# A change to a kernel

A Trainium2 kernel in raw Bass. Each change is traced through the code before it is run; then its result is given, and at the end why.

## The inputs

From the reference program:

~~~python
D_MODEL = 1024
BATCH = 1
SEQ = 256
DEPTH = 1
DEC_BATCH = 1
DEC_SEQ = 1024
PAST_LEN = 256
GRID_W = 64
EPS = 1e-6
D_FOURIER = 256
N_FOURIER_GROUPS = 4
D_FOURIER_GROUP = D_FOURIER // N_FOURIER_GROUPS
D_CONV = 256
CONV_WIDTH = 31
D_MLSTM = 512
N_HEADS_M = 4
HEAD_DIM_M = D_MLSTM // N_HEADS_M
N_DIRS = 2
CHUNK = 128
N_GATES = 2 * N_DIRS * N_HEADS_M
D_MIX = D_FOURIER + D_CONV + D_MLSTM
D_IN_PROJ = D_FOURIER + 2 * D_CONV + 4 * D_MLSTM + N_GATES
N_EXPERTS = 16
N_EXPERT_GROUPS = 4
EXPERTS_PER_GROUP = N_EXPERTS // N_EXPERT_GROUPS
TOP_K = 2
D_EXPERT = 256
N_MOD = 6
kernel_name = 'hybrid_fnet_conformer_mlstm_moe_diffusion_step'
~~~

The reference program's inputs, by name, type and shape:

~~~text
x_prompt: float32 [1, 256, 1024]
x_sample: float32 [1, 1024, 1024]
state_C: float32 [1, 1, 2, 4, 128, 128]
state_n: float32 [1, 1, 2, 4, 128]
state_m: float32 [1, 1, 2, 4]
c: float32 [1, 1024]
c_ctx: float32 [1024]
w_ada: float32 [1, 1024, 6144]
b_ada: float32 [1, 6144]
norm1_g: float32 [1, 1024]
norm2_g: float32 [1, 1024]
w_in: float32 [1, 1024, 2832]
w_fnet: float32 [1, 256, 256]
w_dw: float32 [1, 31, 256]
b_dw: float32 [1, 256]
conv_ln_g: float32 [1, 256]
conv_ln_b: float32 [1, 256]
w_pw: float32 [1, 256, 256]
b_gate: float32 [1, 16]
g_mh: float32 [1, 512]
w_out: float32 [1, 1024, 1024]
w_router: float32 [1024, 16]
b_router: float32 [16]
w_exp_gate: float32 [1, 16, 1024, 256]
w_exp_up: float32 [1, 16, 1024, 256]
w_exp_down: float32 [1, 16, 256, 1024]
final_g: float32 [1024]
~~~

## The kernel

This version passes the check below. Parts that the changes do not touch are left out, as marked.

~~~python
import numpy as np
import concourse.bass as bass
from concourse import mybir
from contextlib import ExitStack
F32 = mybir.dt.float32
F32R = mybir.dt.float32r
I32 = mybir.dt.int32
BF16 = mybir.dt.bfloat16
U32 = mybir.dt.uint32
ALU = mybir.AluOpType
ACT = mybir.ActivationFunctionType
AX = mybir.AxisListType
P = 128
D = 1024
KD = D // P
TP, TS = 256, 1024
T = TP + TS
NT = T // P
PT_TILES = TP // P
HT = T // 2
# ... lines 21 to 23 left out
NE, NGRP, EPG = 16, 4, 4
# ... lines 25 to 47 left out
def program(nc, a, o):
    ctx = ExitStack()
    def sbuf(name, shape, dt=F32):
        return ctx.enter_context(nc.sbuf_tensor(name, shape, dt))
    def sem(name):
        return ctx.enter_context(nc.semaphore(name))
# ... lines 54 to 62 left out
    RA = sbuf("RA", [P, 8 * T])
    RS = sbuf("RS", [P, 4 * D])
    with nc.sbuf_tensor("slot_parts", [P, NSLOT * T], F32R) as slot_parts:
        aTl = slot_parts[:, 19 * D:19 * D + 2 * FE].rearrange("p (b j t) -> p b j t", b=2, j=2)
    RB = sbuf("RB", [P, NSLOT * T])
# ... lines 68 to 74 left out
    RC = sbuf("RC", [P, NT * NH * (HD + 1)])
# ... lines 76 to 78 left out
    RW = sbuf("RW", [P, 4 * D])
    RE = sbuf("RE", [P, 3 * T])
    rows1_ = sbuf("rows1", [P, P])
    rows2_ = sbuf("rows2", [P, P])
    rows1, rows2 = rows1_[0:NROWS1, :], rows2_[0:ADA_FIRST, :]
    part = (rows1_, rows2_)
    gsum4 = sbuf("gsum4", [P, NE])
    gsel = gsum4[:, 0:2]
    ident = sbuf("ident", [P, P])
    colv = sbuf("colv", [P, NROWS1])
    bada = sbuf("bada", [P, ADA_FIRST])
    mod = sbuf("mod", [P, 2, ADA_FIRST])
    silc = sbuf("silc", [P, KD, 2])
    sc1 = sbuf("sc1", [P, 2, KD])
    gvec = sbuf("gvec", [ROWG, 3])
    ss = sbuf("ss", [P, 4, NT])
    mhalf = sbuf("mhalf", [P, NT])
    onesd = sbuf("onesd", [P, P])
    maskf = sbuf("maskf", [P, P])
    maskb = sbuf("maskb", [P, P])
    gcol = sbuf("gcol", [P, 4, NT, 2, NH])
    dec = sbuf("dec", [P, 2, NH, NT])
    small = sbuf("small", [ROWG, 4, NT])
    dens = sbuf("dens", [P, 4, NH])
    hss = sbuf("hss", [P, 3, NT, NH])
    uprompt = sbuf("uprompt", [P, 2, TP + 2 * PAD])
# ... lines 105 to 137 left out
    psum = ctx.enter_context(nc.psum_tensor("psum", [P, 8, 512], F32))
# ... lines 139 to 181 left out
    ones1 = sbuf("ones1", [P, 1])
# ... lines 183 to 196 left out
    g2row = RC[:, 4 * D:5 * D]
    A2 = RW[:, 0:2 * D].rearrange("p (s c) -> p s c", s=2)
    B2 = RW[:, 2 * D:4 * D].rearrange("p (s c) -> p s c", s=2)
    rb = (NSLOT + 10) * HT
    ga1 = RB[:, rb:rb + 2 * D].rearrange("p (s c) -> p s c", s=2)
    ga2 = RB[:, rb + 2 * D:rb + 4 * D].rearrange("p (s c) -> p s c", s=2)
    fg = RB[:, rb + 4 * D:rb + 5 * D]
    NX = 2
    xr = RB[:, 10 * HT:10 * HT + NX * D].rearrange("p (b c) -> p b c", b=NX)
    x1 = RA[:, 5 * D:7 * D].rearrange("p (b c) -> p b c", b=2)
    h2 = RE[:, 0:2 * D].rearrange("p (b c) -> p b c", b=2)
    h2T = [RB[:, GT * HT:GT * HT + D].rearrange("p (k t) -> p k t", k=KD),
           RB[:, (NSLOT + GT) * HT:(NSLOT + GT) * HT + D].rearrange("p (k t) -> p k t", k=KD)]
    wr = sbuf("wr", [P, KD, 2 * NE])
    tabf = uprompt[:, :, :].rearrange("p a b -> p (a b)")
    upper = tabf[:, 0:P]
    NTAB = 37 + NE + NE + P
    CONSTB = tabf[:, P:P + NTAB]
    b128 = CONSTB[:, 0:37]
    mod3 = CONSTB[:, 37:37 + NE]
    brow = CONSTB[:, 37 + NE:37 + 2 * NE]
# ... lines 218 to 223 stand in the diff
    wslot, ofprompt = maskf[:, 0:NBLK], maskf[:, NBLK:2 * NBLK]
    idxU = maskb[:, NBLK:2 * NBLK + 1].bitcast(U32)
    idxc = sbuf("idxc", [P, 2, 1], U32)
    eidI = sbuf("eidI", [P, NBLK], I32)
    offI = sbuf("offI", [P, NBLK], I32)
    endI = sbuf("endI", [P, NE], I32)
    listI = sbuf("listI", [P, NE], I32)
    trip = sbuf("trip", [P, 1], I32)
    tripm = sbuf("tripm", [P, 2], I32)
    WE = KD * 2 * FE + 2 * D
    WPART = 3
    wexp = RB[:, 0:3 * WE]
    xg = RW[:, 0:2 * D].rearrange("p (b c) -> p b c", b=2)
    xT = RW[:, 2 * D:4 * D].rearrange("p (b k t) -> p b k t", b=2, k=KD)
    mb = 3 * WE
    act_g = RB[:, mb:mb + 2 * FE].rearrange("p (b f) -> p b f", b=2)
    act_a = RB[:, mb + 2 * FE:mb + 4 * FE].rearrange("p (b f) -> p b f", b=2)
    assert mb + 4 * FE <= 19 * D and 19 * D + 2 * FE <= rb + 2 * D
    G_U = SK * 2 * FE
    D_U = KD * 2 * FE
    SPLIT0 = 2 * NCH + HK + NT - 1 + 2 + NT - MORE
    yb = RE[:, 0:2 * D].rearrange("p (b c) -> p b c", b=2)
    gmix, gmix_last = RC[:, 4 * D:5 * D], RE[:, 2 * D:3 * D]
    token = RE[:, 2 * D:2 * D + T]
    rowid = maskf[:, 2 * NBLK:3 * NBLK]
    yparts = esplit[:, 1, :, G_U:G_U + LATE * D].rearrange("p v (b c) -> p v b c", b=LATE)
    SUM_BANK = (4, 6, 2, 0)
    xacc = RB[:, 0:NT * D].rearrange("p (t c) -> p t c", t=NT)
    sqb = RB[:, 10 * D:12 * D].rearrange("p (b c) -> p b c", b=2)
    outb = RB[:, 12 * D:15 * D].rearrange("p (b c) -> p b c", b=3)
    h2_dram = nc.dram_tensor("h2_scratch", (T, D), F32, kind="Internal").ap()
    acc_dram = nc.dram_tensor("acc_scratch", (T + P, D), F32, kind="Internal").ap()
    modrow_dram = nc.dram_tensor("modrow_scratch", (2, 32 * P), F32, kind="Internal").ap()
    mrow_ok = sem("mrow_ok")
    mrow_out = sem("mrow_out")
    tab_in = sem("tab_in")
    tab_ok = sem("tab_ok")
    wo_in = sem("wo_in")
    rows_b = sem("rows_b")
    o_ps = sem("o_ps")
    x1_ok = sem("x1_ok")
    h2_ok = sem("h2_ok")
# ... lines 266 to 271 stand in the diff
    sig_ok = sem("sig_ok")
    rstep = sem("rstep")
    pos_ps = sem("pos_ps")
    onehot = sem("onehot")
    tok_ps = sem("tok_ps")
    route_ok = sem("route_ok")
    w_full = sem("w_full")
    idx_ok = sem("idx_ok")
    xg_full = [sem("xg_full0"), sem("xg_full1")]
    xt_ps = sem("xt_ps")
    xt_ok = sem("xt_ok")
    xl_ok = sem("xl_ok")
    ah_ok = sem("ah_ok")
    gu_ps = sem("gu_ps")
    sg_ok = sem("sg_ok")
    a_ok = sem("a_ok")
    at_ps = sem("at_ps")
    at_ok = sem("at_ok")
    dn_ps = sem("dn_ps")
    yb_ok = sem("yb_ok")
    half_ps = sem("half_ps")
    idxs_ok = sem("idxs_ok")
# ... lines 294 to 316 left out
    ss_ok = sem("ss_ok")
    rstd_ok = sem("rstd_ok")
# ... lines 319 to 398 left out
        last = n == NU - 1
# ... lines 400 to 431 left out
    NTE = NT * NE
    score, selv, rank, hot1, hot2, taken, tmp16, cum = (scratch(NTE) for _ in range(8))
# ... lines 434 to 437 left out
    free0 = 10 * HT + NX * D
# ... lines 439 to 450 left out
    first_hot = 2 * D + 3 * NTE
    hot12 = RE[:, first_hot:first_hot + 2 * NTE].rearrange("p (j t e) -> p t j e", j=2, e=NE)
# ... lines 453 to 468 left out
    def _(sp):
# ... lines 470 to 477 left out
        for h in range(2):
# ... lines 479 to 511 left out
            if h == 1:
                sp.wait_ge(gout, GOUT_ALL)
                for d in range(2):
                    sp.dma_start(gm_dram[d], rowG[32 * d:32 * d + NH, :]).then_inc(gm_out, 16)
                    sp.dma_start(dec_dram[d], small[32 * d:32 * d + NH, 3, :]).then_inc(gm_out, 16)
                    sp.dma_start(o[4][0, 0, d:d + 1, :].rearrange("a h -> h a"), small[32 * d:32 * d + NH, 2, 0:1],
                                 allow_slow_non_contiguous=True).then_inc(out_done, 16)
# ... lines 519 to 549 left out
        for b in range(3):
            sp.dma_start(modrow_dram[:, MROWS[b][2] * P:MROWS[b][3] * P], modrow(b)).then_inc(mrow_out, 16)
# ... lines 552 to 554 left out
        sp.dma_start(wr[:, :, :], a["w_router"]).then_inc(tab_in, 16)
        sp.wait_ge(gtr_ps, 4)
        sp.wait_ge(mrow_out, 48)
        for d in range(2):
            sp.dma_start(Cst[:, 2 + d, :, 0:HD], a["state_C"][d].rearrange("h d e -> d h e")).then_inc(st_in, 16)
            sp.dma_start(Cst[:, 2 + d, :, HD:E1], a["state_n"][d].rearrange("h (d a) -> d h a", a=1),
                         allow_slow_non_contiguous=True).then_inc(st_in, 16)
        for n in range(2, NU):
            sp.wait_ge(e_ok, n - 1)
            load_maxima(n)
            if n == 2:
                sp.wait_ge(pw_ps, 2)
                sp.wait_ge(fn_ok, JOINED)
                for k in range(4):
                    sp.dma_start(wout(k), a["w_out"][k]).then_inc(wo_in, 16)
        for c in range(2):
            last = max(n for n in range(NU) if UNITS[n][0] == c)
            sp.wait_ge(c_ok, NH * (last + 1))
            sp.dma_start(o[2][0, 0, c].rearrange("h d e -> d h e"), Cst[:, c, :, 0:HD]).then_inc(out_done, 16)
            sp.dma_start(o[3][0, 0, c].rearrange("h (d a) -> d h a", a=1), Cst[:, c, :, HD:E1],
                         allow_slow_non_contiguous=True).then_inc(out_done, 16)
        sp.wait_ge(u_ps, NU)
        for k in range(4, KD):
            sp.dma_start(wout(k), a["w_out"][k]).then_inc(wo_in, 16)
        sp.dma_start(g2row, a["norm2_g"].partition_broadcast(P)).then_inc(rows_b, 16)
        sp.wait_ge(mrow_out, 48)
        for q in range(2):
            sp.dma_start(A2[:, q], modrow_dram[q, 2 * D:3 * D].partition_broadcast(P)).then_inc(rows_b, 16)
# ... lines 583 to 593 stand in the diff
            load_x(t)
        for t in range(NT):
            if t + NX < NT:
                sp.wait_ge(x1_ok, 2 * (t + 1))
                load_x(t + NX)
            if t < NT - 1:
                store_h2(t)
        WP = WE // WPART
        def load_expert(r, src, came):
            if came is not None:
                sp.wait_ge(w_full, came)
            for q in range(WPART):
                sp.dma_start(wexp[:, r * WE + q * WP:r * WE + (q + 1) * WP], src[:, q * WP:(q + 1) * WP]).then_inc(w_full, 16)
# ... lines 607 to 612 stand in the diff
        load_expert(0, a["w_exp"][0], None)
        sp.wait_ge(mix_ok, NH * NT)
        for q in range(2):
            sp.dma_start(ga2[:, q], modrow_dram[q, 3 * D:4 * D].partition_broadcast(P)).then_inc(rows_b, 16)
        sp.dma_start(fg, a["final_g"].partition_broadcast(P)).then_inc(rows_b, 16)
        sp.wait_ge(route_ok, 4)
        sp.wait_ge(xg_full[0], 16)
        sp.wait_ge(xg_full[1], 16)
        def listed(n):
            e = sp.value_load(listI[0:1, n], min_val=0, max_val=NE - 1)
            return a["w_exp"][bass.ds(e, 1)].rearrange("a p n -> (a p) n")
        load_expert(2, listed(slice(2, 3)), 16 * WPART * 2)
        with sp.Fori(1, NE // 3) as i:
            for r in range(3):
                done = sp.value_load(endI[0:1, bass.ds(i * 3 + (r - 3), 1)], min_val=1, max_val=NBLK)
                src = listed(bass.ds(i * 3 + r, 1))
                sp.wait_ge(w_full, i * (48 * WPART) + 16 * WPART * r)
                sp.wait_ge(gu_ps, done)
                sp.wait_ge(wlo_ok, done * 3 + SPLIT0)
                load_expert(r, src, None)
        done = sp.value_load(endI[0:1, NE - 4:NE - 3], min_val=1, max_val=NBLK)
# ... lines 634 to 654 left out
    def _(gp):
# ... lines 656 to 663 left out
        nc.gpsimd.memset(onesd[:, :], 1.0 / 256).then_inc(const_ok, 1)
# ... lines 665 to 672 left out
        for q, t in enumerate(INPUT_ORDER):
            gp.wait_ge(ss_ok, q + 1)
            nc.gpsimd.tensor_scalar(ss[:, 1, t:t + 1], ss[:, 0, t:t + 1], 1.0 / D, EPS, ALU.mult, ALU.add)\
                .then_inc(rstd_ok, 1)
            gp.wait_ge(rstd_ok, 2 * q + 1)
            nc.gpsimd.tensor_tensor(ss[:, 2, t:t + 1], ss[:, 1, t:t + 1], mhalf[:, 0:1], ALU.pow)\
                .then_inc(rstd_ok, 1)
# ... lines 680 to 700 left out
        for n, (c, d, t) in enumerate(UNITS):
# ... lines 702 to 704 left out
            nc.gpsimd.tensor_tensor(Hd[:, d, t].rearrange("p (h e) -> p h e", h=NH), numb[:, :, 0:HD],
                                    dens[:, 2, :].unsqueeze(2).broadcast_to([P, NH, HD]), ALU.mult).then_inc(h_ok, 1)
# ... lines 707 to 712 left out
        nc.gpsimd.memset(onesd[:, :], 1.0).then_inc(const_ok, 1)
# ... lines 714 to 718 left out
        def root(n, col):
            gp.wait_ge(ss_ok, n)
            nc.gpsimd.tensor_scalar(ss[:, 1, col:col + 1], ss[:, 0, col:col + 1], 1.0 / D, EPS, ALU.mult, ALU.add).then_inc(rstd_ok, 1)
            gp.wait_ge(rstd_ok, 2 * n - 1)
            nc.gpsimd.tensor_tensor(ss[:, 2, col:col + 1], ss[:, 1, col:col + 1], mhalf[:, 0:1], ALU.pow).then_inc(rstd_ok, 1)
# ... lines 724 to 747 left out
        nc.gpsimd.tensor_copy(idxsc[:, 0], idxS[:, 0:1]).then_inc(idxs_ok, 1)
        pairs = gp.value_load(tripm[0:1, 1:2], min_val=1, max_val=NBLK // 2 - 3)
        def refill(i, j):
            gp.wait_ge(xt_ps, i * 2 + (j + 1))
            gp.wait_ge(idx_ok, i * 2 + (3 + j))
            gp.wait_ge(xg_full[1 - j], i * 16 + 16 * (j + 1))
            col = i * 2 + (3 + j)
            nc.gpsimd.tensor_copy(idxc[:, 1 - j], idxU[:, col:col + 1] if isinstance(col, int) else idxU[:, bass.ds(col, 1)])\
              .then_inc(idx_ok, 1)
            fetch(j)
        for j in range(2):
            refill(0, j)
        for j in range(2):
            refill(1, j)
            add_rows(j, j, slice(j + 1, j + 2))
        with gp.Fori(0, pairs) as i:
            for j in range(2):
                refill(i + 2, j)
                add_rows(j, i * 2 + (2 + j), bass.ds(i * 2 + (3 + j), 1))
        for j in range(3 - LATE):
            add_rows(j % 2, pairs * 2 + (2 + j), bass.ds(pairs * 2 + (3 + j), 1))
        for t in range(NT):
# ... lines 770 to 782 stand in the diff
            act.wait_ge(lpart_ps, t + 1)
            nc.scalar.activation(part[t % 2][:, :], psum[:, 6 if t < BATCH else 7, 256:256 + P], ACT.Copy).then_inc(lpart_ok, 1)
        def final_square(t):
            if t in HELD:
                act.wait_ge(o_ps, O_ALL + t + 1)
            else:
                act.wait_ge(x1_ok, SUMS[t])
            if t >= 2:
                act.wait_ge(ss_ok, 2 * NT + t - 1)
            nc.scalar.activation(sqb[:, t % 2].rearrange("p (b c) -> p b c", b=2), final_rows(t), ACT.Square,
                                 accum_out=ss[:, 0, t:t + 1]).then_inc(ss_ok, 1)
        def row_high(b, written):
            act.wait_ge(yb_ok, written)
            nc.scalar.activation(yparts[:, 0, b], yb[:, (b + LATE - 1) % 2], ACT.Copy).then_inc(yhi_ok, 1)
        act.dma_start(rows1[:, :], a["rows1"]).then_inc(rows_in, 16)
        act.dma_start(rows2[:, :], a["rows2"]).then_inc(rows_in, 16)
        act.dma_start(possel[:, :, :], a["possel"]).then_inc(pos_in, 16)
        act.dma_start(postab[:, :], a["postab"]).then_inc(pos_in, 16)
        act.dma_start(gvec[:, :], a["gvec"]).then_inc(pos_in, 16)
        act.dma_start(poscol[:, :], a["poscol"]).then_inc(x_in[NT - 1], 16)
        act.wait_ge(cols_ok, 1)
# ... lines 804 to 808 left out
        def squares_of_input(t):
# ... lines 810 to 813 left out
            nc.scalar.activation(xntile(t), xtile(t), ACT.Square, accum_out=ss[:, 0, t:t + 1]).then_inc(ss_ok, 1)
# ... lines 815 to 953 left out
        def squares(h):
# ... lines 955 to 957 left out
            for j in range(2):
                nc.scalar.activation(sq[h][:, j], PT[:, h, CA + j], ACT.Square).then_inc(sq_ok, 1)
# ... lines 960 to 1024 left out
        for n, (c, d, t) in enumerate(UNITS):
# ... lines 1026 to 1035 left out
            for q in due(n, 1):
                ft = DONE[q][1]
                act.wait_ge(hsum_ok, q + 1)
                for hd in range(NH):
                    nc.scalar.activation(Hd[:, 1, ft, hd * HD:(hd + 1) * HD], Hd[:, 0, ft, hd * HD:(hd + 1) * HD], ACT.Square,
                                         accum_out=hss[:, 0, ft, hd:hd + 1]).then_inc(hsq_ok, 1)
        def mix_high(t):
            h, cols = tile_cols(t)
            act.wait_ge(half_ps, t if t <= MORE else t + 1)
            nc.scalar.activation(mixp[:, 0], PT[:, h, 0:HK, cols], ACT.Copy).then_inc(whi_ok, 1)
        def heads_high(t):
            h, cols = tile_cols(t)
            if t == MORE:
                act.wait_ge(mod_ok, 6 + 2)
                act.wait_ge(h2_ok, 2 * PT_TILES)
                for k in range(2):
                    nc.scalar.activation(heads_hi[:, k], wout(HK + k), ACT.Copy).then_inc(whi_ok, 1)
            act.wait_ge(mix_ok, NH * t + 2)
            nc.scalar.activation(headp[:, t % 2, 0], PT[:, h, QQ:QQ + 2, cols], ACT.Copy).then_inc(whi_ok, 1)
        act.wait_ge(fn_ok, JOINED)
        act.wait_ge(hn_ok, NT)
        act.wait_ge(wo_in, 16 * HK)
        mix_high(1)
# ... lines 1059 to 1068 stand in the diff
            if t + 2 < NT:
# ... lines 1070 to 1078 stand in the diff
        xbanks = psum[:, 4:6, :].rearrange("p b c -> p (b c)")
        def x_chan(r, n):
            act.wait_ge(xt_ps, n)
            nc.scalar.activation(xT[:, r, SK:KD].rearrange("p k t -> p (k t)"), xbanks[:, SK * P:D], ACT.Copy)
            nc.scalar.activation(xTh[:, r].rearrange("p k t -> p (k t)"), xbanks[:, 0:SK * P], ACT.Copy).then_inc(xt_ok, 1)
        def a_high(r, n):
            act.wait_ge(at_ps, n)
            nc.scalar.activation(aTh[:, r].rearrange("p j t -> p (j t)"), psum[:, 6, 0:2 * P], ACT.Copy).then_inc(ah_ok, 1)
        def gate_high(r, blk, read):
            need = act.value_load(eidI[0:1, blk], min_val=16 * WPART, max_val=16 * WPART * NE)
            off = act.value_load(offI[0:1, blk], min_val=0, max_val=2 * WE)
            act.wait_ge(w_full, need)
            if read is not None:
                act.wait_ge(gu_ps, read)
            nc.scalar.activation(esplit[:, r, 0, 0:G_U], wexp[:, bass.ds(off, G_U)], ACT.Copy).then_inc(whi_ok, 1)
        def down_high(r, blk, read):
            need = act.value_load(eidI[0:1, blk], min_val=16 * WPART, max_val=16 * WPART * NE)
            off = act.value_load(offI[0:1, blk], min_val=0, max_val=2 * WE)
            act.wait_ge(w_full, need)
            if read is not None:
                act.wait_ge(dn_ps, read)
# ... lines 1100 to 1139 left out
    def _(pe):
# ... lines 1141 to 1170 left out
        def warm(n, bank=1):
# ... lines 1172 to 1273 left out
        def mm(out, lhsT, rhs, start=True, stop=True, **kw_):
            return nc.tensor.matmul(out, lhsT, rhs, start=start, stop=stop, **kw_)
# ... lines 1276 to 1278 left out
        for h in range(2):
            for g in range(2):
                for j in range(2):
                    last = mm(psum[:, 4 + 2 * h + g, 0:GW], onesd[:, :], PT[:, h, CA + j, g * GW:(g + 1) * GW], j == 0, j == 1)
# ... lines 1283 to 1285 left out
        for j in range(2):
            for v in range(2):
                last = mm(psum[:, 4 + j, v * NG:(v + 1) * NG], bdcs[:, v * P:(v + 1) * P], wf[:, j, :])
# ... lines 1289 to 1296 left out
        def variance(h):
            pe.wait_ge(sq_ok, 2 * (h + 1))
            for g in range(2):
                for j in range(2):
                    last = mm(psum[:, VAR_BANK[h] + g, 0:GW], onesd[:, :], sq[h][:, j, g * GW:(g + 1) * GW], j == 0, j == 1)
# ... lines 1302 to 1309 left out
        for v in range(2):
            for j in range(2):
                last = mm(psum[:, 2, v * NG:(v + 1) * NG], fold_p[:, v, j, :], wfc[:, j, v, :], j == 0, j == 1)
        last.then_inc(ab_ps, 1)
        pe.wait_ge(var_ok, 2)
        for j in range(2):
            last = mm(psum[0:2, 0, 0:NG], mirror[:, 0, j, 0:Q4 + 1:Q4], wfc[:, j, 0, :], j == 0, j == 1)
        last.then_inc(ab_ps, 1)
        for g in range(4):
            for i in range(2):
                for j in range(2):
                    last = mm(psum[:, 4 + g, i * NG:(i + 1) * NG], fold[:, g, j, i * P:(i + 1) * P], wfc[:, j, g // 2, :], j == 0, j == 1)
# ... lines 1322 to 1325 left out
        for jo in range(2):
            out, c = psum[:, 1, jo * (P + 1):(jo + 1) * (P + 1)], slice(jo * P, (jo + 1) * P)
            mm(out, ABp[:, 0, c], ctp[:, 0:P + 1], True, False)
            mm(out, ABx[:, c], ctpx, False, True)
        for jo in range(2):
            last = mm(psum[:, 1, 2 * (P + 1) + jo * (P - 1):2 * (P + 1) + (jo + 1) * (P - 1)], ABp[:, 1, jo * P:(jo + 1) * P], ctp[:, P + 1:2 * P])
        last.then_inc(yt_ps, 1)
        pe.wait_ge(ab_ok, AB_X + 2)
        for jo in range(2):
            for i in range(2):
                last = mm(psum[:, 2 + jo, 0:Q4], AB[:, 1, i, jo * P:(jo + 1) * P], ctso[:, 0, i, :], i == 0, i == 1)
        last.then_inc(yt_ps, 1)
        pe.wait_ge(ab_ok, AB_X + 3)
        for jo in range(2):
            for i in range(2):
                mm(psum[:, 4 + jo, 0:Q4 + 1], AB[:, 0, i, jo * P:(jo + 1) * P], ctse[:, i, :], i == 0, False)
            last = mm(psum[:, 4 + jo, 0:Q4 + 1], ABx[:, jo * P:(jo + 1) * P], ctsx, False, True)
        last.then_inc(yt_ps, 1)
        pe.wait_ge(ab_ok, AB_ALL)
        for jo in range(2):
            for g in range(2):
                for i in range(2):
                    last = mm(psum[:, 6 + jo, g * Q4:(g + 1) * Q4], AB[:, 2 + g, i, jo * P:(jo + 1) * P], ctso[:, 1 + g, i, :], i == 0, i == 1)
        last.then_inc(yt_ps, 1)
        def pointwise(h):
            pe.wait_ge(z_ok, 2 * (h + 1))
            for jo in range(2):
                for g in range(2):
                    for j in range(2):
                        last = mm(psum[:, 4 * h + 2 * jo + g, 0:GW], wpw[:, j, jo * P:(jo + 1) * P], PT[:, h, CA + j, g * GW:(g + 1) * GW],
# ... lines 1356 to 1365 left out
        def scores(n):
# ... lines 1367 to 1370 left out
            for hd in range(NH):
                last = mm(psum[:, 0, hd * P:(hd + 1) * P], PT[:, h, KK + hd, cols], PT[:, h, QQ + hd, cols])
# ... lines 1373 to 1380 left out
        for n, (c, d, t) in enumerate(UNITS):
# ... lines 1382 to 1390 left out
            for hd in range(NH):
                last = mm(psum[:, 4 + hd // 2, (hd % 2) * E1:(hd % 2 + 1) * E1], PT[:, h, QQ + hd, cols], Cst[:, c, hd])
# ... lines 1393 to 1395 left out
            pe.wait_ge(st_ok, n + 1)
            if n >= 1:
                pe.wait_ge(num_ok, n)
            for hd in range(NH):
                last = mm(psum[:, 2 + hd // 2, (hd % 2) * E1:(hd % 2 + 1) * E1], St[:, n % 2, hd], vaug[:, t, hd])
            last.then_inc(intra_ps, 1)
            pe.wait_ge(kw_ok, NH * (n + 1))
            if n >= 1:
                pe.wait_ge(c_ok, NH * n)
            for hd in range(NH):
                last = mm(psum[:, 6 + hd // 2, (hd % 2) * E1:(hd % 2 + 1) * E1], kw[:, n % 2, hd], vaug[:, t, hd])
            last.then_inc(u_ps, 1)
        def heads_back(t):
            pe.wait_ge(hn_ok, TILE_Q[t] + 1)
            if t >= 1:
                pe.wait_ge(mix_ok, NH * t)
            for hd in range(NH):
                last = nc.tensor.transpose(psum[:, 7, hd * P:(hd + 1) * P], Hd[:, 1, t, hd * HD:(hd + 1) * HD], ident[:, :])
            last.then_inc(htr_ps, 1)
        def route(t):
            if t >= 1:
# ... lines 1417 to 1423 stand in the diff
                    last.then_inc(h2tr_ps, 1)
        def part_logits(t):
            pe.wait_ge(h2T_ok, t + 1)
            if t == BATCH:
                pe.wait_ge(mix_ok, NH * NT)
            for k in range(KD):
                if k == 4 and t == NT - 1:
                    pe.wait_ge(h2T_ok, NT + 1)
                g = 32 * (k % 4)
                last = mm(psum[g:g + 32, 6 if t < BATCH else 7, 256:256 + P], wr[:, k], h2T[t % 2][:, k], k < 4, k >= 4)
            last.then_inc(lpart_ps, 1)
        def logits(t):
            pe.wait_ge(lpart_ok, t + 1)
            mm(psum[:, 6 if t < BATCH else 7, t * NE:(t + 1) * NE], part[t % 2][:, :], gsum4[:, :]).then_inc(lg_ps, 1)
        MIX = (0, 1, 2, 3, QQ, QQ + 1, QQ + 2, QQ + 3)
        pe.wait_ge(c_ok, NH * NU)
        pe.wait_ge(wo_in, 16 * 4)
        def positions_of(t0, t1, out):
            e = slice(t0 * NE, t1 * NE)
            mm(out, upper, taken[:, e], True, False)
            return mm(out, onesd[:, :], cum[:, e], False, True)
        for t in range(NT):
            h, cols = tile_cols(t)
            if t >= 2:
                pe.wait_ge(x1_ok, 2 * t - 3)
            for g, k in [(g, k) for g in range(2) for k in range(KD)] if t == NT - 1 else [(None, k) for k in range(KD)]:
# ... lines 1450 to 1470 left out
                    parts = mixp[:, 0, k], mixp[:, 1, k], wout_hi[:, k], wout_lo[:, k]
                elif HK <= k < HK + 2 and t >= MORE:
                    parts = headp[:, t % 2, 0, k - HK], headp[:, t % 2, 1, k - HK], heads_hi[:, k - HK], heads_lo[:, k - HK]
                else:
                    parts = None
                for half in range(2) if g is None else (g,):
                    out, c = psum[:, 2 * (t % 2) + half, :], slice(half * 512, (half + 1) * 512)
                    if parts:
                        mm(out, parts[0], parts[2][:, c], k == 0, False)
                        mm(out, parts[0], parts[3][:, c], False, False)
                    else:
                        last = mm(out, PT[:, h, MIX[k], cols], wout(k)[:, c], k == 0, k == KD - 1)
                if parts:
                    for half in range(2) if g is None else (g,):
                        last = mm(psum[:, 2 * (t % 2) + half, :], parts[1], parts[2][:, half * 512:(half + 1) * 512], False, False)
                if (k == HK - 1 or (k == HK + 1 and t == MORE - 1)) and g is None:
                    last.then_inc(half_ps, 1)
                if k == KD - 1:
                    last.then_inc(o_ps, 1)
            if t + 2 < NT:
                heads_back(t + 2)
            if t >= 1:
# ... lines 1493 to 1498 stand in the diff
        logits(NT - 1)
        warm(FILL[1])
        pe.wait_ge(onehot, 2)
        positions_of(BATCH, NT, psum[:, 0, 0:(NT - BATCH) * NE])
        mm(psum[:, 1, 0:NE], onesd[:, :], total).then_inc(pos_ps, 1)
        def per_slot(rhs, bank, n, ready):
            pe.wait_ge(onehot, ready)
            for q in range(N2):
                last = mm(psum[:, bank, 0:n * NBLK], offhot(q), rhs[:, q], q == 0, q == N2 - 1)
            last.then_inc(tok_ps, 1)
        pe.wait_ge(x1_ok, X1_ALL)
        warm(FILL[2], 3)
        per_slot(blkhot, 2, 2, 3)
        warm(FILL[3], 3)
        pe.wait_ge(route_ok, 3)
        pairs = pe.value_load(trip[0:1, 0:1], min_val=1, max_val=NBLK // 2 - 1)
        def x_trans(r, full, read):
            pe.wait_ge(xg_full[r], full)
            if read is not None:
                pe.wait_ge(xt_ok, read)
                pe.wait_ge(xl_ok, read)
# ... lines 1520 to 1522 left out
        def gate_up(r, blk, have, split):
# ... lines 1524 to 1527 left out
            for k in range(SK, KD):
                mm(psum[:, r, :], xT[:, r, k], wexp[:, bass.ds(off + k * 2 * FE, 2 * FE)], k == SK, False)
            pe.wait_ge(xl_ok, have)
            pe.wait_ge(wlo_ok, split)
            for k in range(SK):
                for xp, v in ((xTh, 0), (xTl, 0), (xTh, 1)):
                    last = mm(psum[:, r, :], xp[:, r, k], esplit[:, r, v, k * 2 * FE:(k + 1) * 2 * FE], False,
# ... lines 1535 to 1542 left out
        def down(r, n, split, bank=2):
# ... lines 1544 to 1548 left out
            for g in range(2):
                for j in range(2):
                    c = G_U + j * D + g * 512
                    for ap, v in ((aTh, 0), (aTl, 0), (aTh, 1)):
                        last = mm(psum[:, bank + g, :], ap[:, r, j], esplit[:, r, v, c:c + 512], j == 0 and ap is aTh and v == 0,
# ... lines 1554 to 1567 left out
        def held_rows(t):
            pe.wait_ge(x_in[t], 64 if t == NT - 1 else 48)
            for g in range(2):
                mm(summed_rows(t)[:, g], ident[:, :], xacc[:, t, g * 512:(g + 1) * 512], True, False)
        def late_rows(t, b):
            for v in range(2):
                for g in range(2):
                    last = mm(summed_rows(t)[:, g], owner[:, b, t * P:(t + 1) * P], yparts[:, v, b, g * 512:(g + 1) * 512],
# ... lines 1576 to 1588 left out
        for t in range(NT):
            if t >= 4:
                pe.wait_ge(o_ok, t - 3) if t - 4 in HELD else pe.wait_ge(x1_ok, SUMS[t - 4])
# ... lines 1592 to 1598 left out
    def _(dve):
        nc.vector.memset(psum[:, 2:4, :], 0.0).then_inc(wcol_ok, 1)
        dve.wait_ge(ident_ok, 2)
        nc.vector.tensor_reduce(gsum4[:, :], ident[:, :].rearrange("p (j q) -> p q j", j=4)[:, 0:NE, :], AX.X, ALU.add).then_inc(wcol_ok, 1)
# ... lines 1603 to 1619 left out
        def norm(t):
            dve.wait_ge(rstd_ok, 2 * (INPUT_ORDER.index(t) + 1))
            nc.vector.tensor_scalar(xntile(t), xtile(t), ss[:, 2, t:t + 1], None, ALU.mult).then_inc(xn_ok, 1)
# ... lines 1623 to 1626 left out
        def modulation(i):
# ... lines 1628 to 1631 left out
            g1 = colv[:, C_G1 + 4 * i:C_G1 + 4 * i + 4].unsqueeze(1).broadcast_to([P, 2, 4])
            nc.vector.tensor_tensor(mod[:, :, k], cols[:, :, k], bada[:, k].unsqueeze(1).broadcast_to([P, 2, 4]), ALU.add).then_inc(mod_ok, 1)
            nc.vector.tensor_tensor(mod[:, :, kc], cols[:, :, kc], bada[:, kc].unsqueeze(1).broadcast_to([P, 2, 4]), ALU.add).then_inc(mod_ok, 1)
# ... lines 1635 to 1675 left out
        per = lambda ap, r, c0, c1: ap[r, c0 // P:c1 // P].unsqueeze(2).broadcast_to([NH, (c1 - c0) // P, P])
# ... lines 1677 to 1832 left out
        for h in range(2):
            dve.wait_ge(rst_ok, 3 + h)
            x = PT[:, h, CA:CA + 2]
            nc.vector.tensor_tensor(x, x, sq[h][:, 1].unsqueeze(1).broadcast_to([P, 2, HT]), ALU.mult).then_inc(scl_ok, 1)
        dve.wait_ge(gcol_ok, 8)
        nc.vector.tensor_scalar(gcol[:, 2], gcol[:, 2], SCALE, None, ALU.mult).then_inc(wcol_ok, 1)
        def decay_logs(n):
# ... lines 1840 to 1843 left out
            mask = (maskf if d == 0 else maskb)[:, :].unsqueeze(1).broadcast_to([P, NH, P])
# ... lines 1845 to 1873 left out
        for n, (c, d, t) in enumerate(UNITS):
# ... lines 1875 to 1899 left out
            for q in due(n, 3):
                ft = DONE[q][1]
                dve.wait_ge(hrs_ok, 2 * (q + 1))
                nc.vector.tensor_tensor(Hd[:, 1, ft].rearrange("p (h e) -> p h e", h=NH),
                                        Hd[:, 0, ft].rearrange("p (h e) -> p h e", h=NH),
                                        hss[:, 2, ft].unsqueeze(2).broadcast_to([P, NH, HD]), ALU.mult).then_inc(hn_ok, 1)
# ... lines 1906 to 1932 left out
        four = lambda w: w.rearrange("p (n i j) -> p n i j", i=EPG, j=EPG)
        grp = lambda ap: ap.rearrange("p (n j) -> p n j", j=EPG)
        def ranks(dst, vals, gt, eq):
            n = vals.shape[1] // EPG
            gt, eq = gt[:, 0:n * EPG * EPG], eq[:, 0:n * EPG * EPG]
            other = grp(vals).unsqueeze(2).broadcast_to([P, n, EPG, EPG])
            self_ = vals.rearrange("p (n i) -> p n i", i=EPG).unsqueeze(3).broadcast_to([P, n, EPG, EPG])
            then(nc.vector.tensor_tensor(four(gt), other, self_, ALU.is_gt))
            then(nc.vector.tensor_tensor(four(eq), other, self_, ALU.is_equal))
            then(nc.vector.tensor_tensor(four(eq), four(eq), ties.unsqueeze(1).broadcast_to([P, n, EPG, EPG]), ALU.mult))
            then(nc.vector.tensor_tensor(four(gt), four(gt), four(eq), ALU.add))
            then(nc.vector.tensor_reduce(dst, grp(gt), AX.X, ALU.add))
        def choose(t0, t1, gt, eq):
            n, e, g = t1 - t0, slice(t0 * NE, t1 * NE), slice(t0 * NGRP, t1 * NGRP)
            then(nc.vector.tensor_tensor(te(selv[:, e]), te(score[:, e]), brow.unsqueeze(1).broadcast_to([P, n, NE]), ALU.add))
            ranks(rank[:, e], selv[:, e], gt, eq)
            then(nc.vector.scalar_tensor_tensor(hot2[:, e], rank[:, e], 2.0, selv[:, e], ALU.is_lt, ALU.mult))
            then(nc.vector.tensor_reduce(gsum[:, g], grp(hot2[:, e]), AX.X, ALU.add))
            ranks(grank[:, g], gsum[:, g], gt, eq)
            then(nc.vector.tensor_scalar(gbest[:, g], grank[:, g], 0.0, None, ALU.is_equal))
            gb4 = gbest[:, g].unsqueeze(2).broadcast_to([P, n * NGRP, EPG])
# ... lines 1954 to 1959 left out
        def slots_in(t0, t1, position, prod, hot):
# ... lines 1961 to 1963 left out
            then(nc.vector.tensor_tensor(pr, hot12[:, t0:t1], te(position).unsqueeze(2).broadcast_to([P, t1 - t0, 2, NE]), ALU.mult))
            then(nc.vector.tensor_reduce(place_in[:, q].rearrange("p (t j) -> p t j", j=2), pr, AX.X, ALU.add))
            then(nc.vector.tensor_tensor(passed[:, 0:n], place_in[:, q].unsqueeze(2).broadcast_to([P, n, NT - 1]),
                                         b128[:, 1:NT].unsqueeze(1).broadcast_to([P, n, NT - 1]), ALU.is_ge))
            then(nc.vector.tensor_reduce(full_of[:, q], passed[:, 0:n], AX.X, ALU.add))
            then(nc.vector.scalar_tensor_tensor(offs[:, q], full_of[:, q], -float(P), place_in[:, q], ALU.mult, ALU.add))
            then(nc.vector.tensor_tensor(hot, offs[:, q].unsqueeze(2).broadcast_to([P, n, P]), iota.unsqueeze(1).broadcast_to([P, n, P]),
# ... lines 1971 to 1973 left out
        for i in range(1, EPG):
# ... lines 1975 to 1980 left out
        for q in range(2):
            nc.vector.scalar_tensor_tensor(A2[:, q], A2[:, q], 1.0, g2row, ALU.add, ALU.mult).then_inc(mod_ok, 1)
        def normed(t):
            q = 0 if t < PT_TILES else 1
            dve.wait_ge(rstd_ok, 2 * (NT + t + 1))
            if t == 0:
                dve.wait_ge(mod_ok, 6 + 2)
            if t >= 2:
                dve.wait_ge(h2tr_ps, t - 1)
            n = 2 * t
            for c in halves(t):
                nc.vector.scalar_tensor_tensor(h2[:, t % 2, c], x1[:, t % 2, c], ss[:, 2, t:t + 1], A2[:, q, c], ALU.mult, ALU.mult)\
                  .then_inc(h2_ok, 1)
                dve.wait_ge(h2_ok, n + 1)
                nc.vector.tensor_tensor(h2[:, t % 2, c], h2[:, t % 2, c], B2[:, q, c], ALU.add).then_inc(h2_ok, 1)
                n += 2
        def halves(t):
            return (slice(0, D),) if t < NT - 1 else (slice(0, 512), slice(512, D))
        for t in range(NT):
            q = 0 if t < PT_TILES else 1
            if t == 0:
                dve.wait_ge(hn_ok, NT)
            if t == 1:
                dve.wait_ge(htr_ps, 4)
            if t >= 2:
                dve.wait_ge(h2_out[t % 2], 32 * (t // 2))
            dve.wait_ge(x_in[t], 48 if t == NT - 1 else 32)
            for i, c in enumerate(halves(t)):
                dve.wait_ge(o_ps, t + 1 + i)
                out = psum[:, 2 * (t % 2):2 * (t % 2) + 2, :] if t < NT - 1 else psum[:, 2 * (t % 2) + i:2 * (t % 2) + i + 1, :]
                n = out.shape[1]
# ... lines 2012 to 2019 stand in the diff
                if t + 2 >= MORE:
                    heads_low(t + 2)
            if t == BATCH:
                dve.wait_ge(sig_ok, 1)
                choose(0, BATCH, *pairs_a)
                nc.vector.nop().then_inc(onehot, 1)
            if t == BATCH + 1:
# ... lines 2027 to 2032 stand in the diff
        both = big[:, 0:N2 * NE].rearrange("p (t j e) -> p t j e", j=2, e=NE)
        then(nc.vector.tensor_tensor(both, hot12, te(score).unsqueeze(2).broadcast_to([P, NT, 2, NE]), ALU.mult))
        then(nc.vector.tensor_reduce(wtok[:, :, :], both, AX.X, ALU.add))
        then(nc.vector.tensor_tensor(wsum, wtok[:, :, 0], wtok[:, :, 1], ALU.add))
        then(nc.vector.reciprocal(wsum, wsum))
        then(nc.vector.tensor_tensor(wtok[:, :, :], wtok[:, :, :], wsum.unsqueeze(2).broadcast_to([P, NT, 2]), ALU.mult))
        then(nc.vector.memset(counts, 1.0))
        dve.wait_ge(pos_ps, 2)
        eb = big[:, 0:NE * NT].rearrange("p (e b) -> p e b", b=NT)
        then(nc.vector.tensor_tensor(eb, psum[:, 1, 0:NE].unsqueeze(2).broadcast_to([P, NE, NT]),
                                     b128[:, 0:NT].unsqueeze(1).broadcast_to([P, NE, NT]), ALU.is_gt))
        then(nc.vector.tensor_reduce(nblk, eb, AX.X, ALU.add))
        then(nc.vector.tensor_tensor_scan(ends, counts, nblk, 0.0, ALU.mult, ALU.add))
        then(nc.vector.tensor_tensor(counts, ends, nblk, ALU.subtract))
        then(nc.vector.tensor_tensor(both, hot12, counts.unsqueeze(1).unsqueeze(1).broadcast_to([P, NT, 2, NE]), ALU.mult))
        then(nc.vector.tensor_reduce(base_of.rearrange("p (t j) -> p t j", j=2), both, AX.X, ALU.add))
        slots_in(BATCH, NT, psum[:, 0, 0:(NT - BATCH) * NE], big[:, 0:2 * (NT - BATCH) * NE], offhot_late)
        then(nc.vector.tensor_tensor(base_of, base_of, full_of, ALU.add))
        then(nc.vector.tensor_tensor(inblk, base_of.unsqueeze(2).broadcast_to([P, N2, NBLK]),
                                     iota[:, 0:NBLK].unsqueeze(1).broadcast_to([P, N2, NBLK]), ALU.is_equal))
        nc.vector.tensor_scalar(blkhot[:, :, 0], inblk, gfree[:, 6 * N2 + 60:6 * N2 + 61], None, ALU.mult)
        nc.vector.tensor_tensor(blkhot[:, :, 1].rearrange("p (t j) b -> p t j b", j=2), inblk.rearrange("p (t j) b -> p t j b", j=2),
                                iota[:, 0:NT].unsqueeze(2).unsqueeze(3).broadcast_to([P, NT, 2, NBLK]), ALU.mult).then_inc(onehot, 1)
        ee = big[:, 0:NBLK * 15].rearrange("p (b e) -> p b e", e=15)
        then(nc.vector.tensor_tensor(ee, ends[:, 0:15].unsqueeze(1).broadcast_to([P, NBLK, 15]),
                                     iota[:, 0:NBLK].unsqueeze(2).broadcast_to([P, NBLK, 15]), ALU.is_le))
        then(nc.vector.tensor_scalar(counts, nblk, 0.0, None, ALU.is_gt))
        then(nc.vector.memset(counts[:, 0:2], 1.0))
        then(nc.vector.tensor_tensor(ee, ee, counts[:, 0:15].unsqueeze(1).broadcast_to([P, NBLK, 15]), ALU.mult))
        then(nc.vector.tensor_reduce(eidf, ee, AX.X, ALU.add))
# ... lines 2063 to 2065 left out
        then(nc.vector.tensor_tensor(m5, eidf.unsqueeze(2).broadcast_to([P, NBLK, 5]),
                                     iota[:, 3:16:3].unsqueeze(1).broadcast_to([P, NBLK, 5]), ALU.is_ge))
# ... lines 2068 to 2071 left out
        then(nc.vector.tensor_reduce(third, m5, AX.X, ALU.add))
# ... lines 2073 to 2075 left out
        then(nc.vector.tensor_reduce(gsum[:, 0:1], eidf[:, 0:17], AX.X, ALU.add))
# ... lines 2077 to 2087 left out
        then(nc.vector.tensor_tensor(re_, counts.unsqueeze(1).broadcast_to([P, NE, NE]),
                                     iota[:, 0:NE].unsqueeze(2).broadcast_to([P, NE, NE]), ALU.is_equal))
        then(nc.vector.tensor_tensor(rv, re_, ends.unsqueeze(1).broadcast_to([P, NE, NE]), ALU.mult))
        then(nc.vector.tensor_reduce(total, rv, AX.X, ALU.add))
        then(nc.vector.tensor_scalar(endI[:, :], total, 1.0, None, ALU.max))
        then(nc.vector.tensor_tensor(rv, re_, iota[:, 0:NE].unsqueeze(1).broadcast_to([P, NE, NE]), ALU.mult))
        then(nc.vector.tensor_reduce(total, rv, AX.X, ALU.add))
        then(nc.vector.tensor_copy(listI[:, :], total))
        nc.vector.nop().then_inc(route_ok, 1)
        def slot_weights():
# ... lines 2098 to 2102 left out
            for v in range(3):
                last = nc.vector.tensor_tensor(blkw[:, :, v], inblk, wpart[:, v].unsqueeze(2).broadcast_to([P, N2, NBLK]), ALU.mult)
# ... lines 2105 to 2212 left out
        def add_late(t):
# ... lines 2214 to 2216 left out
            nc.vector.tensor_tensor(x, x, summed_rows(t), ALU.add).then_inc(x1_ok, 1)
        for q in range(NT + LAG):
# ... lines 2219 to 2221 left out
            if t >= 0:
                dve.wait_ge(rstd_ok, 2 * (2 * NT + t + 1))
                if t >= 3:
                    dve.wait_ge(ob_out[t % 3], 16 * (t // 3))
                nc.vector.scalar_tensor_tensor(outb[:, t % 3].rearrange("p (b c) -> p b c", b=2), final_rows(t), ss[:, 2, t:t + 1],
# ... lines 2227 to 2324 left out
~~~

## The check

Each version is built for the chip and then run in the instruction-level simulator with its race detector on. The run must end, and the outputs must be finite and agree with the reference within bounds. A version can fail by a data race, a semaphore race, a deadlock, NaN or inf, wrong values, a read of memory that it has not written, or a refusal by the build. The simulator fills memory that was never written with NaN and refuses most reads of bytes that still belong to an earlier tile.

## Change 1, to the kernel above

~~~diff
--- before.py
+++ after.py
@@ -218,6 +218,9 @@
     iota = CONSTB[:, 37 + 2 * NE:NTAB]
     tokid = tabf[:, P + NTAB:P + NTAB + NT]
     ties = tabf[:, P + NTAB + NT:P + NTAB + NT + EPG * EPG].rearrange("p (i j) -> p i j", i=EPG)
+    shift_in = tabf[:, P + NTAB + NT + EPG * EPG:P + NTAB + NT + EPG * EPG + KD * NE].rearrange("p (k e) -> p k e", k=KD)
+    shift_col = sbuf("shift_col", [P, KD])
+    shift_row = sbuf("shift_row", [P, NE])
     wtok = sbuf("wtok", [P, NT, 2])
     idxS = maskb[:, 0:NBLK].bitcast(U32)
     idxsc = sbuf("idxsc", [P, 2, 1], U32)
@@ -266,6 +269,7 @@
     h2_out = [sem("h2_out0"), sem("h2_out1")]
     h2tr_ps = sem("h2tr_ps")
     h2T_ok = sem("h2T_ok")
+    shift_ok = sem("shift_ok")
     lg_ps = sem("lg_ps")
     lpart_ps = sem("lpart_ps")
     lpart_ok = sem("lpart_ok")
@@ -583,11 +587,13 @@
             sp.dma_start(B2[:, q], modrow_dram[q, D:2 * D].partition_broadcast(P)).then_inc(rows_b, 16)
         for q in range(2):
             sp.dma_start(ga1[:, q], modrow_dram[q, 0:D].partition_broadcast(P)).then_inc(rows_b, 16)
+        sp.dma_start(shift_col[:, :], modrow_dram[1, D:2 * D].rearrange("(k p) -> p k", p=P),
+                     allow_slow_non_contiguous=True).then_inc(shift_ok, 16)
         def load_x(t):
             src = a["x_prompt"][t * P:(t + 1) * P] if t < PT_TILES else xs_dram[(t - PT_TILES) * P:(t - PT_TILES + 1) * P]
             sp.dma_start(xr[:, t % NX], src).then_inc(x_in[t], 16)
         def store_h2(t):
-            sp.wait_ge(h2_ok, 2 * (t + 1) + (2 if t == NT - 1 else 0))
+            sp.wait_ge(h2_ok, 2 * (t + 1) + (1 if t == NT - 1 else 0))
             sp.dma_start(h2_dram[t * P:(t + 1) * P], h2[:, t % 2]).then_inc(h2_out[t % 2], 16)
             sp.dma_start(acc_dram[t * P:(t + 1) * P], x1[:, t % 2]).then_inc(h2_out[t % 2], 16)
         for t in range(NX):
@@ -607,6 +613,7 @@
         sp.wait_ge(o_ps, O_ALL)
         sp.wait_ge(x1_ok, X1_ALL)
         sp.wait_ge(wlo_ok, SPLIT0)
+        sp.wait_ge(ss_ok, 2 * NT)
         load_expert(1, a["w_exp"][1], None)
         store_h2(NT - 1)
         sp.wait_ge(lg_ps, NT)
@@ -770,13 +777,13 @@
             root(2 * NT + t + 1, t)
     @block.scalar
     def _(act):
-        def h2_transposed(t):
+        def h2_transposed(t, banks=(0, 1)):
             cols = h2T[t % 2][:, :, :].rearrange("p (b k) t -> p b (k t)", b=2)
             act.wait_ge(h2tr_ps, t + 1)
             if t < NT - 1:
                 nc.scalar.activation(cols, psum[:, 4:6, :], ACT.Copy).then_inc(h2T_ok, 1)
                 return
-            for b in range(2):
+            for b in banks:
                 act.wait_ge(h2tr_ps, NT + b)
                 nc.scalar.activation(cols[:, b], psum[:, 4 + b, :], ACT.Copy).then_inc(h2T_ok, 1)
         def logits_part(t):
@@ -1059,10 +1066,13 @@
         for k in range(HK):
             nc.scalar.activation(wout_hi[:, k], wout(k), ACT.Copy).then_inc(whi_ok, 1)
         for t in range(NT):
+            if t == NT - 1:
+                h2_transposed(t, (0,))
             act.wait_ge(x1_ok, 2 * (t + 1) if t < NT - 1 else X1_ALL)
             if t >= 2:
                 act.wait_ge(h2_out[t % 2], 32 * (t // 2))
-            nc.scalar.activation(h2[:, t % 2], x1[:, t % 2], ACT.Square, accum_out=ss[:, 0, t:t + 1]).then_inc(ss_ok, 1)
+            junk = h2[:, t % 2] if t < NT - 1 else xr[:, t % NX]
+            nc.scalar.activation(junk, x1[:, t % 2], ACT.Square, accum_out=ss[:, 0, t:t + 1]).then_inc(ss_ok, 1)
             if t == BATCH:
                 act.wait_ge(lg_ps, BATCH)
                 nc.scalar.activation(score[:, 0:BATCH * NE], psum[:, 6, 0:BATCH * NE], ACT.Sigmoid).then_inc(sig_ok, 1)
@@ -1070,9 +1080,9 @@
                 mix_high(t + 2)
                 if t + 2 >= MORE:
                     heads_high(t + 2)
-            h2_transposed(t)
+            h2_transposed(t, (1,))
             logits_part(t)
-        act.wait_ge(lg_ps, NT)
+        act.wait_ge(shift_ok, 21)
         nc.scalar.activation(score[:, BATCH * NE:], psum[:, 7, BATCH * NE:NTE], ACT.Sigmoid).then_inc(sig_ok, 1)
         act.wait_ge(route_ok, 3)
         pairs = act.value_load(tripm[0:1, 0:1], min_val=1, max_val=NBLK // 2 - 2)
@@ -1417,7 +1427,7 @@
                 pe.wait_ge(h2T_ok, t)
             for k in range(KD):
                 if k % 4 == 0 and (k == 0 or t == NT - 1):
-                    pe.wait_ge(h2_ok, 2 * (t + 1) + (2 if k else 0))
+                    pe.wait_ge(h2_ok, 2 * (t + 1) if t < NT - 1 or k else 2 * t + 1)
                 last = nc.tensor.transpose(psum[:, 4 + k // 4, (k % 4) * P:(k % 4 + 1) * P], h2[:, t % 2, k * P:(k + 1) * P],
                                            ident[:, :])
                 if k == KD - 1 or (t == NT - 1 and k == 3):
@@ -1493,6 +1503,8 @@
                 part_logits(t - 1)
         logits(NT - 2)
         pe.wait_ge(x1_ok, 2 * (NT - 1))
+        pe.wait_ge(shift_ok, 18)
+        mm(psum[:, 0, 0:NE], onesd[:, :], shift_row[:, :]).then_inc(shift_ok, 1)
         warm(FILL[0])
         route(NT - 1)
         part_logits(NT - 1)
@@ -2012,8 +2024,19 @@
                 nc.vector.tensor_tensor(x1[:, t % 2, c].rearrange("p (b c) -> p b c", b=n), out,
                                         ga1[:, q, c].rearrange("p (b c) -> p b c", b=n), ALU.mult).then_inc(x1_ok, 1)
                 dve.wait_ge(x1_ok, 2 * (t + i) + 1)
+                if t == NT - 1 and i == 0:
+                    dve.wait_ge(h2tr_ps, t - 1)
                 nc.vector.tensor_tensor(x1[:, t % 2, c], x1[:, t % 2, c], xr[:, t % NX, c], ALU.add).then_inc(x1_ok, 1)
-            normed(t)
+                if t == NT - 1:
+                    dve.wait_ge(x1_ok, 2 * (t + i) + 2)
+                    nc.vector.tensor_tensor(h2[:, t % 2, c], x1[:, t % 2, c], A2[:, q, c], ALU.mult).then_inc(h2_ok, 1)
+            if t < NT - 1:
+                normed(t)
+            if t == 2:
+                dve.wait_ge(shift_ok, 16)
+                nc.vector.tensor_tensor(shift_in, wr[:, :, 0:NE], shift_col[:, :].unsqueeze(2).broadcast_to([P, KD, NE]), ALU.mult).then_inc(shift_ok, 1)
+                dve.wait_ge(shift_ok, 17)
+                nc.vector.tensor_reduce(shift_row[:, :], shift_in.rearrange("p k e -> p e k"), AX.X, ALU.add).then_inc(shift_ok, 1)
             if t + 2 < NT:
                 mix_tile(t + 2)
                 mix_low(t + 2)
@@ -2027,6 +2050,16 @@
                 dve.wait_ge(pos_ps, 1)
                 slots_in(0, BATCH, psum[:, 6, 0:BATCH * NE], picked, offhot_batch)
         then(nc.vector.tensor_scalar(gfree[:, 6 * N2 + 60:6 * N2 + 61], tokid[:, 0:1], 1.0, None, ALU.add))
+        dve.wait_ge(shift_ok, 19)
+        nc.vector.tensor_copy(shift_row[:, :], psum[:, 0, 0:NE]).then_inc(shift_ok, 1)
+        last = NT - 1
+        dve.wait_ge(rstd_ok, 4 * NT)
+        dve.wait_ge(h2tr_ps, NT + 1)
+        nc.vector.scalar_tensor_tensor(h2[:, last % 2], h2[:, last % 2], ss[:, 2, last:NT], B2[:, 1], ALU.mult, ALU.add).then_inc(h2_ok, 1)
+        dve.wait_ge(shift_ok, 20)
+        dve.wait_ge(lg_ps, NT)
+        own = psum[:, 7, last * NE:NTE]
+        nc.vector.scalar_tensor_tensor(own, own, ss[:, 2, last:NT], shift_row[:, :], ALU.mult, ALU.add).then_inc(shift_ok, 1)
         dve.wait_ge(sig_ok, 2)
         choose(BATCH, NT, *pairs_b)
         nc.vector.tensor_tensor(total, cum[:, NTE - NE:NTE], taken[:, NTE - NE:NTE], ALU.add).then_inc(onehot, 1)
~~~

### Trace

1. Hunks, in order.
- 218: `shift_in` as a view of `tabf`; new `shift_col` [P,8] and `shift_row` [P,16].
- 266: semaphore `shift_ok`.
- 583: SP DMA into `shift_col`, +16; `store_h2` waits `h2_ok` at +1 instead of +2 for the last tile.
- 607: SP waits `ss_ok` 2*NT before `load_expert(1)`.
- 770: `h2_transposed` takes `banks`.
- 1059/1070: ACT copies bank 4 before the last square, whose junk output moves to `xr`; bank 5 follows. The sigmoid waits `shift_ok` 21 instead of `lg_ps` NT.
- 1417: `h2_ok` thresholds for the last tile's transposes.
- 1493: PE matmul of `shift_row` into bank 0.
- 2012: DVE writes h2 = x1*A2 for tile 9, and builds `shift_in` and `shift_row` at t=2.
- 2027: DVE reads back bank 0, finishes h2, and corrects bank 7 in place.

2. Is the algebra the same? With T = 1280, NT = 10. Before: h2 = x1*rstd*A2 + B2, and the logits were h2 @ wr. Now tile 9's logits are rstd*((x1*A2) @ wr) + B2 @ wr. Tile 9 has q = 1, and `modrow_dram[1, D:2 * D]` is the source of `B2[:, 1]`. `"(k p) -> p k"` puts feature k*128+p at partition p, matching the transposed `h2T[...][:, k]` against `wr[:, k]`. `gsum4` sums the four 32-row groups and keeps 16 columns each, so `wr[:, :, 0:NE]` is the right half. Ones times `shift_row` sums the partitions into every row. The formula holds, with only fp32 rounding differences.

3. Do the `shift_in` bytes fit? The start is 128+197+10+16 = 351 (NTAB = 37+16+16+128), and the end is 351+128 = 479. `uprompt` has 2*(256+2*PAD) columns, at least 512 even with PAD 0, so the view is in bounds. The diff shows `ties` ending at 351. Whether an unseen view uses 351..479 stands in left-out lines. The conv use of uprompt is long over: DVE is then past `hn_ok` NT and the o projections.

4. SBUF space: the new tensors take 32 + 64 = 96 bytes. Several allocations and NROWS1 are left out, so the total cannot be formed.

5. `shift_ok` by hand. DMA: 16. DVE at t=2 waits 16, multiplies (17), waits 17, reduces (18). PE waits 18, matmul (19). DVE waits 19, copies (20), waits 20, corrects `own` (21). ACT waits 21. Can a wait be met by other increments? Each engine increment follows a wait on the full preceding value, so there is one order only. The Trainium skill's DMA page advises a dedicated semaphore, zero at first DMA use, with waits at multiples of 16. Here it starts at 0, and the only wait on the DMA is at 16; the engine increments come after all of it has landed. The mixture is ordered.

6. DMA source: `sp.wait_ge(mrow_out, 48)` stands before it, so modrow is written. The element runs are slow but flagged: 1024 elements over 16 engines are 64 each, far below 65,535.

7. Is `wr` in SBUF when DVE reads it at t=2? Its DMA increments `tab_in` with the table loads. DVE's wait on `tab_in` is left out. DVE uses `iota` and `b128` from the same loads; the printed lines alone do not settle this.

8. `h2_ok`: tiles 0..8 give 18. Tile 9 gives 19 (half 0), 20 (half 1), 21 (final). PE: k=0 waits 2*9+1 = 19, k=4 waits 20. `store_h2(9)` waits 2*10+1 = 21. All agree.

9. `x1_ok` for t=9: waits 19 and 21 for the adds, new waits 20 and 22 before the h2 products. X1_ALL must be 18+4 = 22, and the counts match.

10. Writing h2 slot 1 at tile 9: tile 7 was the last user. Its store is covered by `dve.wait_ge(h2_out[t % 2], 32 * (t // 2))` = 128, its transposes by the added `dve.wait_ge(h2tr_ps, t - 1)` = 8. ACT's square no longer touches that slot at tile 9. The in-place final h2 waits `h2tr_ps` NT+1 = 11, and tile 9 gives 10 and 11, so both transpose halves have read the raw product. `rstd_ok` 4*NT = 40 equals the old 2*(10+9+1).

11. ACT's junk in xr slot 1: DVE's last read of it is the add giving `x1_ok` 22, for which ACT waits. Does expert 1's DMA collide? WE = 6144, so it writes RB 6144..12288; xr is 6400..8448. `sp.wait_ge(ss_ok, 2 * NT)` = 20 follows the tile 9 square, so the collision is prevented.

12. Is there a cycle from ACT's early bank-4 copy? ACT at t=9 needs `h2tr_ps` 10, from PE `route(9)` after `h2_ok` 19, from DVE half 0 after `o_ps` 10 and `h2tr_ps` 8. `route(9)` also needs `x1_ok` 18 and `shift_ok` 18, from DVE at tiles 8 and 2. `logits(8)` needs ACT's tile 8 part copy, which precedes. Half 1 on DVE does not need ACT's square. The square gives `ss_ok` 20, gpsimd gives rstd 40, then DVE's final steps run; `lg_ps` 10 needs the tile 9 part copy, which ACT does after bank 5. No edge goes back.

13. `h2T_ok`: bank 4 gives 10, bank 5 gives 11; `part_logits(9)` waits 10 and then 11 at k=4. PE writes bank 5 while ACT reads bank 4, which are different banks.

14. Bank 0: tile 8's projection lived in banks 0 and 1, read by DVE before `x1_ok` 18, which PE waits for. `warm` goes to bank 1 by default. The next printed bank-0 writer is `positions_of(BATCH, NT, ...)` after `onehot` 2, which DVE raises after waiting 20 on its own copy. `shift_row` is overwritten only after 19, when PE has read it. `onesd` must be 1.0 by then: the batch positions use it earlier for `pos_ps` 1, though PE's wait for that memset is left out.

15. Bank 7: `own` is columns 144..160. DVE waits `lg_ps` 10, after PE's part sums and ACT's copy of 256..384. PE then uses bank 1 until `onehot` 2. ACT's sigmoid follows at 21, which carries `lg_ps` transitively. One PSUM tensor input, fp32 output in PSUM and a [P,1] SBUF scalar are legal on VectorE by the Trainium skill's PSUM page.

16. B2 is now read later: its bytes become xT, written by ACT only after `route_ok` 3, which comes from DVE after this read.

17. Forecast: no fault is found in the printed lines. The riskiest new access is the square's junk in `xr` against expert 1's load, closed by `sp.wait_ge(ss_ok, 2 * NT)`. What remains is the unseen `tab_in` wait, the unseen users of `tabf`, and SBUF room. A pass is expected.

Verdict before the run: it passes the check (chance of passing: 77 in 100).

### Result

The version passed the check.

## Why change 1 passed

A near version failed with a data race:

~~~text
PsumBankConflict: PSUM bank conflict (core 0): PE WRITE(psum) and the earlier DVE READ(psum) both use PSUM bank 7, partitions 0-31, and nothing orders them: the earlier instruction is DVE instruction #801 and engine PE is only synchronized with DVE instructions through #799.
Prior Instruction I-8532 : DVE TensorCopy wait:S[shift_ok]>=19 out=[dt.float32@shift_row_set:[[16, 128], [1, 16]]] in=[dt.float32@psum_set+3968:[[4096, 128], [1, 16]]]  update:S[shift_ok]++1
[cut]
~~~

From that version to this one:

~~~diff
--- before.py
+++ after.py
@@ -1503,7 +1503,7 @@
                 part_logits(t - 1)
         logits(NT - 2)
+        pe.wait_ge(x1_ok, 2 * (NT - 1))
         pe.wait_ge(shift_ok, 18)
-        mm(psum[:, 7, 256 + P:256 + P + NE], onesd[:, :], shift_row[:, :]).then_inc(shift_ok, 1)
-        pe.wait_ge(x1_ok, 2 * (NT - 1))
+        mm(psum[:, 0, 0:NE], onesd[:, :], shift_row[:, :]).then_inc(shift_ok, 1)
         warm(FILL[0])
         route(NT - 1)
@@ -2052,5 +2052,5 @@
         then(nc.vector.tensor_scalar(gfree[:, 6 * N2 + 60:6 * N2 + 61], tokid[:, 0:1], 1.0, None, ALU.add))
         dve.wait_ge(shift_ok, 19)
-        nc.vector.tensor_copy(shift_row[:, :], psum[:, 7, 256 + P:256 + P + NE]).then_inc(shift_ok, 1)
+        nc.vector.tensor_copy(shift_row[:, :], psum[:, 0, 0:NE]).then_inc(shift_ok, 1)
         last = NT - 1
         dve.wait_ge(rstd_ok, 4 * NT)
~~~

The place most easily broken is the PSUM bank holding the summed shift. PE writes it while routing continues, and DVE reads it later at `nc.vector.tensor_copy(shift_row[:, :], psum[:, 0, 0:NE])`.

The near version used bank 7, columns 384 to 400. The message's offset 3968 is 7*512 + 384. Its DVE TensorCopy #801 was unordered with a PE write to bank 7, partitions 0-31. The part of the message shown does not name the PE instruction. It is likely `part_logits(NT - 1)`, which writes bank 7 by 32-partition groups and waits for neither the copy nor `shift_ok` 20. Disjoint columns do not help: the message's rule is per bank and partitions, and the Trainium skill's PSUM page likewise has collisions by bank and quadrant.

In this version bank 0 is guarded on both sides. Before the matmul, `pe.wait_ge(x1_ok, 2 * (NT - 1))` is 18, so DVE has finished reading tile 8's projection from banks 0 and 1; the near version had that wait after its matmul. Tile 9 uses banks 2 and 3. Afterwards the next printed PE write to bank 0 is `positions_of(BATCH, NT, ...)`, behind `pe.wait_ge(onehot, 2)`. DVE raises that only after `dve.wait_ge(shift_ok, 20)`, which shows the copy complete.

The trace in hindsight. The forecast was right. Step 14 decided it: it found both guards of bank 0, 18 on `x1_ok` before the matmul and `onehot` 2 after the copy. Step 17 ranked another access as riskiest, while the near run failed over the summed shift's bank, bank 7 there, the hazard that step 14 had found closed for bank 0. Steps 3, 4, 7 and 14 left doubts on omitted lines: other users of `tabf`, SBUF room, the `tab_in` wait and PE's wait for `onesd`. The pass settles these for the build and simulator; a chip was not run.

To carry over. When a change adds a small matmul result that another engine reads later, check every PE write to the same bank and partitions until a wait proves that read complete; disjoint columns do not separate them.
